# A change to a kernel

A Trainium2 kernel in raw Bass. Each change is traced through the code before it is run; then its result is given, and at the end why.

## The inputs

From the reference program:

~~~python
D_MODEL = 2048
BATCH = 1
SEQ = 256
DEPTH = 2
CHUNK = 64
Q_BLOCK = 128
MLA_HEADS = 8
MLA_Q_RANK = 512
MLA_KV_RANK = 512
MLA_NOPE = 128
MLA_ROPE = 64
MLA_V = 128
ROPE_THETA = 10000.0
GLA_HEADS = 4
GLA_DK = 128
GLA_DV = 256
GLA_GATE_RANK = 16
GLA_GATE_NORM = 16.0
SGU_BLOCK = 128
SGU_DFF = 2 * D_MODEL
SGU_HALF = SGU_DFF // 2
SGU_GROUPS = 16
SGU_GROUP_DIM = SGU_HALF // SGU_GROUPS
N_EXPERTS = 16
N_GROUPS = 4
EXPERTS_PER_GROUP = N_EXPERTS // N_GROUPS
GROUP_SCORE_K = 2
TOP_K = 2
D_EXPERT = 512
ALPHA = (2.0 * DEPTH) ** 0.25
BETA = (8.0 * DEPTH) ** -0.25
EPS = 1e-6
N_EVEN = (DEPTH + 1) // 2
N_ODD = DEPTH // 2
EVEN_WIDTHS = (MLA_Q_RANK, MLA_KV_RANK, MLA_ROPE,
               GLA_HEADS * GLA_DK, GLA_HEADS * GLA_DK, GLA_HEADS * GLA_DV,
               GLA_GATE_RANK, GLA_HEADS * GLA_DV)
EVEN_SPLITS = tuple(int(c) for c in np.cumsum(EVEN_WIDTHS)[:-1])
EVEN_IN = int(sum(EVEN_WIDTHS))
MIX_WIDTH = MLA_HEADS * MLA_V + GLA_HEADS * GLA_DV
~~~

The reference program's inputs, by name, type and shape:

~~~text
x: float32 [1, 256, 2048]
positions: int32 [1, 256]
ev_w_in: float32 [1, 2048, 4176]
ev_q_norm: float32 [1, 512]
ev_kv_norm: float32 [1, 512]
ev_w_uq: float32 [1, 512, 8, 192]
ev_w_ukv: float32 [1, 512, 8, 256]
ev_w_gk2: float32 [1, 16, 512]
ev_b_gk2: float32 [1, 512]
ev_gla_norm: float32 [1, 256]
ev_w_out: float32 [1, 2048, 2048]
od_w_in: float32 [1, 2048, 4096]
od_sgu_ln_g: float32 [1, 2048]
od_sgu_ln_b: float32 [1, 2048]
od_w_s: float32 [1, 16, 128, 128]
od_b_s: float32 [1, 16, 128]
od_w_out: float32 [1, 2048, 2048]
ln_mix_g: float32 [2, 2048]
ln_mix_b: float32 [2, 2048]
ln_ffn_g: float32 [2, 2048]
ln_ffn_b: float32 [2, 2048]
router_w: float32 [2048, 16]
router_b: float32 [16]
moe_w_gate: float32 [2, 16, 2048, 512]
moe_w_up: float32 [2, 16, 2048, 512]
moe_w_down: float32 [2, 16, 512, 2048]
~~~

## The kernel

This version passes the check below. Parts that the changes do not touch are left out, as marked.

~~~python
from contextlib import ExitStack
import numpy as np
import concourse.bass as bass
from concourse import mybir
ALU = mybir.AluOpType
ACT = mybir.ActivationFunctionType
AX_X = mybir.AxisListType.X
F32 = mybir.dt.float32
F32R = mybir.dt.float32r
I32 = mybir.dt.int32
P = 128
D = 2048
SEQ = 256
TT = SEQ // P
KT = D // P
NB = 512
NBLK = D // NB
DEPTH = 2
CHUNK = 64
HEADS, NOPE, ROPE, VD = 8, 128, 64, 128
HALF = ROPE // 2
RANK = 512
GH, GDK, GDV, GRANK = 4, 128, 256, 16
W_IN = 4176
CQ, CKV, KR, GQ, GK, GV, LR, GO = 0, 512, 1024, 1088, 1600, 2112, 3136, 3152
# ... lines 26 to 31 stand in the diff
FAR = 4096.0
C2PI_A, C2PI_B = 6.28125, 0.0019350051879882812
C2PI_C = 2 * np.pi - C2PI_A - C2PI_B
PI_IN = 3.1415925
ROUND = 12582912.0
IN0_FULL = 8
SB_IN0, SB_OUT0 = 0, 9
SB_MOE0 = SB_OUT0 + NBLK
SB_IN1 = SB_MOE0 + 3 * NEXP
SB_OUT1 = SB_IN1 + 8
SB_MOE1 = SB_OUT1 + NBLK
N_ATT_BLOCKS = 2
T_IN0, T_OUT0, T_R0, T_IN1, T_OUT1, T_R1 = range(0, 48, 8)
def land_block(sb):
# ... lines 46 to 53 stand in the diff
def constants():
    c = np.zeros((P, CW), np.float32)
    i = np.arange(P)
    def put(name, value):
        a, b = CONST[name]
        c[:, a:b] = value
    put("ident", np.eye(P))
    put("lower", i[:, None] < i[None, :])
    put("ones", 1.0)
    same = (i[:, None] // CHUNK) == (i[None, :] // CHUNK)
    put("suffix", ((i[:, None] > i[None, :]) & same) / 16.0)
    put("chunk_of", ((i[:, None] // CHUNK) == np.arange(2)[None, :]) / 16.0)
# ... lines 66 to 71 stand in the diff
FILLS = (
    [("gqT", t, "a") for t in range(TT)] + [("lrT", 0, "a")]
    + [("cqT", t, "v") for t in range(TT)] + [("ckvT", t, "v") for t in range(TT)]
    + [("krT", 0, "a")]
# ... lines 76 to 90 left out
    for _k, (_n, _i, _w) in enumerate([f for f in FILLS if f[2] == _who]):
        EMPTIED[(_n, _i)] = (_who, _k + 1)
def build(nc, A, out):
    with ExitStack() as ctx:
        def sem(name):
            return ctx.enter_context(nc.semaphore(name))
        at = [0]
        def sb(name, shape, dt=F32, offset=None):
            size = 4 * int(np.prod(shape[1:]))
            if offset is None:
                offset = at[0]
                at[0] += (size + 31) // 32 * 32
            return nc.alloc_sbuf_tensor_at(name, shape, dt, offset=base + offset)
        base = (nc.sbuf_base + 63) // 64 * 64
        w_land = sb("w_land", [P, 4, 4 * NB])
        split_at = at[0]
        w_hi = sb("w_hi", [P, 4, 4 * NB], F32R)
        w_lo = sb("w_lo", [P, 4, 4 * NB], F32R)
        X = sb("X", [P, TT, D])
        t_at = at[0]
        T_hi = sb("T_hi", [P, KT * SEQ], F32R)
        T_lo = sb("T_lo", [P, KT * SEQ], F32R)
        rows = sb("rows", [P, 2, D])
        const = sb("const", [P, CW])
        rw_hi = sb("rw_hi", [P, KT, NEXP], F32R)
# ... lines 116 to 125 stand in the diff
        x_hi = T_hi[:, :].rearrange("p (a d) -> p a d", a=TT)
        x_lo = T_lo[:, :].rearrange("p (a d) -> p a d", a=TT)
        def cst(name, n=P):
            a, b = CONST[name]
            return const[0:n, a:b]
        ident = cst("ident")
# ... lines 132 to 143 left out
        def over(name, shape, where=o):
            t = sb(name, shape, offset=where[0])
            where[0] += 4 * int(np.prod(shape[1:]))
            return t
# ... lines 148 to 169 left out
        rtmp = over("rtmp", [P, 2, HEADS, HALF], o2)
        assert o2[0] <= t_at + 2 * 4 * KT * SEQ
        o3 = [b_at]
        def moe_buf(name, shape, dt=F32):
            t = sb(name, shape, dt, offset=o3[0])
            o3[0] += (4 * int(np.prod(shape[1:])) + 31) // 32 * 32
# ... lines 176 to 202 stand in the diff
        stats = small[:, 0:TT * 4 * 6].rearrange("p (a n s) -> p a n s", a=TT, n=4)
        meanvar = small[:, 48:52].rearrange("p (a s) -> p a s", a=TT)
        inv_var = small[:, 52:54]
        rstd = small[:, 54:56]
        shift = small[:, 56:58]
        bank = [ctx.enter_context(nc.psum_tensor(f"bank{i}", [P, NB], F32)) for i in range(8)]
        const_in, x_in, rows_in, ws_in = sem("const_in"), sem("x_in"), sem("rows_in"), sem("ws_in")
# ... lines 210 to 225 left out
        logits_done, sigm_done, sel_ready, rank_done, rank_ready, flag_ready, x_scaled = (sem(n) for n in (
            "logits_done", "sigm_done", "sel_ready", "rank_done", "rank_ready", "flag_ready", "x_scaled"))
        sgu_filled, sgu_out, wsT_copied, wsT_ready, v_ready, moe_over = (sem(n) for n in (
            "sgu_filled", "sgu_out", "wsT_copied", "wsT_ready", "v_ready", "moe_over"))
        chain_a, chain_v = sem("chain_a"), sem("chain_v")
        class Stream:
            def __init__(self, tag):
# ... lines 233 to 242 stand in the diff
                self.pt_fill, self.pt_done = s("pt_fill"), s("pt_done")
                self.y_hi_done, self.y_lo_done, self.scat_fill = s("y_hi_done"), s("y_lo_done"), s("scat_fill")
                self.acc0_done, self.acc_done = s("acc0_done"), s("acc_done")
        main = Stream("")
        overflow = [Stream(f"over{layer}_") for layer in range(DEPTH)]
        landed = main.landed
        def ge(eng, s, value):
            if not (isinstance(value, int) and value <= 0):
                eng.wait_ge(s, value)
# ... lines 252 to 270 left out
        def hi(j, n=NB):
            return w_hi[:, j, 0:4 * n].rearrange("p (c n) -> p c n", c=4)
        def lo(j, n=NB):
            return w_lo[:, j, 0:4 * n].rearrange("p (c n) -> p c n", c=4)
# ... lines 275 to 287 left out
        def _(sp):
            sp.dma_start(X[:, 0, :], x_v[:, 0, :]).then_inc(x_in, 16)
            sp.dma_start(X[:, 1, :], x_v[:, 1, :]).then_inc(x_in, 16)
            def load(lb, j, src, s=main, n=NB):
                sp.dma_start(land(j, n), src).then_inc(s.landed[j], 16)
            for j in range(4):
# ... lines 294 to 304 stand in the diff
                [w_ukv[:, :, 0:4, 0:NOPE], w_ukv[:, :, 4:8, 0:NOPE], w_ukv[:, :, 0:4, NOPE:], w_ukv[:, :, 4:8, NOPE:]],
            )
# ... lines 307 to 313 stand in the diff
                        sp.dma_start(w_land[0:GRANK, 0, 0:NB], A["ev_w_gk2"][0]).then_inc(landed[0], 16)
                        sp.dma_start(w_land[GRANK:GRANK + 1, 0, 0:NB], A["ev_b_gk2"]).then_inc(bias_in, 16)
                        continue
                    src = att_units[b][j]
                    heads = src.shape[2]
                    sp.dma_start(w_land[:, j, :].rearrange("p (c h d) -> p c h d", c=4, h=heads), src) \
                        .then_inc(landed[j], 16)
            for b in range(NBLK):
                for j in range(4):
# ... lines 323 to 354 stand in the diff
            for k in range(TT * NBLK):
                a, n = k // NBLK, k % NBLK
                sp.wait_ge(x_ready, 3 * TT * NBLK + k + 1)
                sp.dma_start(out_v[:, a, n * NB:(n + 1) * NB], X[:, a, n * NB:(n + 1) * NB]).then_inc(out_stored, 16)
            sp.wait_ge(out_stored, 16 * TT * NBLK)
        @block.gpsimd
        def _(pool):
            for dst, src in ((const[:], A["const"]), (rw_land[:], A["router_w"].rearrange("(p t) e -> p t e", t=KT)),
# ... lines 363 to 367 left out
                pool.dma_start(dst, src, allow_slow_non_contiguous=True).then_inc(const_in, 16)
            def load_rows(g, b, n):
                if n:
# ... lines 371 to 394 stand in the diff
                        ins = pool.tensor_scalar(X[:, a, :], X[:, a, :], ALPHA, None, ALU.mult)
                    ins.then_inc(x_scaled, 1)
                over_experts(pool, body)
# ... lines 398 to 417 stand in the diff
        def _(pe):
            def three(dst, hi_l, lo_l, hi_r, lo_r, start, stop):
                pe.matmul(dst, hi_l, hi_r, start=start, stop=False)
                pe.matmul(dst, hi_l, lo_r, start=False, stop=False)
                return pe.matmul(dst, lo_l, hi_r, start=False, stop=stop)
            def transposes(t0, src, ready):
                for g in range(8):
# ... lines 425 to 427 left out
                        pe.wait_ge(t_low, t0 + g - 1)
                    for c in range(4):
                        ins = pe.transpose(bank[4 + g % 2][:, c * P:(c + 1) * P], src(a, 4 * q + c), ident)
# ... lines 431 to 437 stand in the diff
                            ins = three(bank[2 * pair + a][:, 0:n], xT_hi[:, t, a * P:(a + 1) * P],
                                        xT_lo[:, t, a * P:(a + 1) * P], hi(j, n)[:, c, :], lo(j, n)[:, c, :],
                                        t == 0, t == KT - 1)
                    ins.then_inc(main.used, 1)
            pe.wait_ge(const_in, 16 * 7)
# ... lines 443 to 570 left out
            for i in range(6):
# ... lines 572 to 576 left out
                for k in range(per):
                    h = h0 + k
                    dst = b[:, k * keys:(k + 1) * keys]
# ... lines 580 to 582 left out
            for i in range(6):
                b = begin("pT", i)
                pe.wait_ge(p_ready, 1 if i < 2 else 2)
                for k in range(4):
                    if i < 2:
                        src = S0[:, 4 * i + k, :]
                    else:
                        m = 4 * (i - 2) + k
                        src = S1[:, m // 2, (m % 2) * P:(m % 2 + 1) * P]
# ... lines 592 to 613 left out
            def route_tokens(layer):
# ... lines 615 to 639 left out
                sel = route[:, 15]
                for a in range(TT):
                    dst = bank[6][:, 64 + 32 * a:64 + 32 * a + NEXP]
                    if a:
                        pe.matmul(dst, cst("ones"), sel[:, 0, :], start=True, stop=False)
                    pe.matmul(dst, cst("lower"), sel[:, a, :], start=a == 0, stop=True)
# ... lines 646 to 662 stand in the diff
                for a in range(TT):
                    pe.matmul(bank[6 + a][:], placeT[:, a * P:(a + 1) * P], y_hi[:, half, :], start=True, stop=False)
# ... lines 665 to 727 stand in the diff
            pe.wait_ge(t_low, T_IN1 + 8)
            gemm_block(SB_IN1, 0)
            gemm_block(SB_IN1 + 1, 1)
            with pe.Fori(1, 4) as i:
# ... lines 732 to 741 left out
            pe.transpose(bank[6][:, 0:GROUPS], bs[:, :], const[0:GROUPS, 0:GROUPS]).then_inc(sgu_filled, 1)
# ... lines 743 to 759 left out
        def _(act):
            chain = Chain(act, chain_a)
            def split(sb, lb, s=main, n=NB, js=range(4)):
                for j in js:
                    act.wait_ge(s.landed[j], 16 * (lb + 1))
                    ge(act, s.used, 4 * (sb - 1) + j + 1)
                    act.copy(w_hi[:, j, 0:4 * n], w_land[:, j, 0:4 * n]).then_inc(s.hi_done, 1)
            def transposed(t0, dst):
                for g in range(8):
                    act.wait_ge(t_filled, t0 + g + 1)
                    act.copy(dst(g), bank[4 + g % 2][:].rearrange("p (c s) -> p c s", c=4)).then_inc(t_high, 1)
# ... lines 771 to 782 left out
            act.wait_ge(const_in, 16 * 7)
            act.copy(rw_hi[:], rw_land[:]).then_inc(rw_high, 1)
# ... lines 785 to 789 left out
            def in0_out(b, half, n=NB):
                act.wait_ge(main.used, 4 * b + 4)
                act.copy(H[:, 0, bass.ds(b * NB, n)], bank[2 * half][:, 0:n]).then_inc(gemm_out_a, 1)
# ... lines 793 to 850 left out
            for a in range(TT):
                v = H[:, a, GO:W_IN]
                act.activation(v, v, ACT.Silu).then_inc(go_silu, 1)
# ... lines 854 to 865 left out
            for i in range(6):
                b = filled("s", i)
                if i < 2:
                    dst = S0[:, 4 * i:4 * i + 4, :]
                else:
                    dst = S1[:, 2 * (i - 2):2 * (i - 2) + 2, :]
# ... lines 872 to 875 left out
            for i in range(6):
                b = filled("pT", i)
                if i < 2:
                    dst = pT0[:, 4 * i:4 * i + 4, :]
                else:
                    dst = pT1[:, 2 * (i - 2):2 * (i - 2) + 2, :, :].rearrange("p h k s -> p (h k) s")
# ... lines 882 to 885 left out
            def experts(s, sb0, e0, lb0):
                split(sb0, lb0, s)
                for q in range(4):
                    tokens_out(s, e0, q)
                def body(e, first, last):
                    E, B, L = e0 + e, sb0 + 3 * e, lb0 + 3 * e
# ... lines 892 to 905 stand in the diff
                    split(B + 2, L + 2, s, js=[3])
                    for n in range(4):
                        act.wait_ge(s.used, 4 * B + 8 + n + 1)
                        ge(act, s.scat_fill, 4 * E + n - 1)
                        act.copy(y_hi[:, n % 2, :], bank[2 + n % 2][:]).then_inc(s.y_hi_done, 1)
                        if not last:
                            split(B + 3, L + 3, s, js=[n])
                over_experts(act, body)
            def tokens_out(s, E, q):
                act.wait_ge(s.xg_fill_h, 4 * E + q + 1)
                act.copy(xg_hi[:, 4 * q:4 * q + 4, :], bank[4][:].rearrange("p (c s) -> p c s", c=4)) \
                    .then_inc(s.xg_out_h, 1)
            def moe(layer):
                layer_norm((0, 3)[layer])
                for k in range(TT * NBLK):
                    a, n = k // NBLK, k % NBLK
                    act.wait_ge(x_ready, 16 * layer + k + 1)
                    act.copy(x_hi[:, a, n * NB:(n + 1) * NB], X[:, a, n * NB:(n + 1) * NB]).then_inc(x_high, 1)
                transposed((T_R0, T_R1)[layer], lambda g: rt_hi[:, g % 2])
                for a in range(TT):
                    act.wait_ge(logits_done, 2 * layer + a + 1)
                    act.activation(route[:, 0, a, :], bank[6 + a][:, 0:NEXP], ACT.Sigmoid).then_inc(sigm_done, 1)
                sb0 = (SB_MOE0, SB_MOE1)[layer]
                experts(main, sb0, layer * NEXP, land_block(sb0))
                act.wait_ge(flag_ready, layer + 1)
                many = act.value_load(flag[0:1, layer:layer + 1])
                with act.If(many > CAP):
                    act.wait_ge(main.used, 4 * (sb0 + 3 * NEXP))
                    act.wait_ge(main.scat_fill, 4 * NEXP * (layer + 1))
# ... lines 935 to 940 left out
            def in1_out(b, half):
                act.wait_ge(main.used, 4 * (SB_IN1 + b) + 4)
# ... lines 943 to 960 left out
            act.copy(bsT[:], bank[6][:, 0:GROUPS]).then_inc(wsT_copied, 1)
            transposed(T_OUT1, xT_group)
            for b in range(1, NBLK):
                split(SB_OUT1 + b, land_block(SB_OUT1 + b))
            moe(1)
        @block.vector
        def _(dve):
# ... lines 968 to 976 stand in the diff
                    dve.tensor_tensor(low(g), bank[4 + g % 2][:].rearrange("p (c s) -> p c s", c=4), high(g),
                                      ALU.subtract).then_inc(t_low, 1)
            def group_of(x):
# ... lines 980 to 982 left out
            def layer_norm(k, x, signal):
# ... lines 984 to 997 left out
                for m in range(TT * NBLK + 1):
                    if m < TT * NBLK:
                        v, g, _ = views[m]
                        dve.wait_ge(ln_scaled, TT * NBLK * k + m + 1)
                        chain(dve.tensor_tensor(v, v, g, ALU.mult))
                    if m:
                        v, _, b = views[m - 1]
                        dve.wait_ge(chain_v, chain.n - (1 if m < TT * NBLK else 0))
                        dve.tensor_tensor(v, v, b, ALU.add).then_inc(signal, 1)
                dve.wait_ge(signal, {0: 8, 1: 16, 2: 8, 3: 24, 4: 32}[k])
                dve.sem_inc(rows_used, 1)
            dve.wait_ge(const_in, 16 * 7)
# ... lines 1010 to 1012 left out
                chain(dve.tensor_scalar(ropet[:, 2, a, :], cst("inv_freq"), posf[:, a:a + 1], None, ALU.mult))
# ... lines 1014 to 1035 left out
            dve.tensor_tensor(rw_lo[:], rw_land[:], rw_hi[:], ALU.subtract).then_inc(rw_split, 1)
            transposed(T_IN0, group_of(xT_hi), group_of(xT_lo))
            split(0)
            def in0_out(b, half, n=NB):
                dve.wait_ge(main.used, 4 * b + 4)
                dve.tensor_copy(H[:, 1, bass.ds(b * NB, n)], bank[2 * half + 1][:, 0:n]).then_inc(gemm_out_v, 1)
# ... lines 1042 to 1068 left out
            dve.tensor_tensor(kr_rot[:, :, HALF:ROPE], ropet[:, 2], ropet[:, 3], ALU.add).then_inc(kr_rotated, 1)
# ... lines 1070 to 1084 left out
            for a in range(TT):
# ... lines 1086 to 1089 left out
                dve.sem_inc(logg_ready, 1)
            for a in range(TT):
# ... lines 1092 to 1103 left out
                dve.tensor_tensor(qrr[:, a, :, HALF:ROPE], rtmp[:, 0], rtmp[:, 1], ALU.add).then_inc(qr_rotated, 1)
# ... lines 1105 to 1166 left out
            def out_projection(sb0, ev0):
                for b in range(NBLK):
                    if b + 1 < NBLK:
                        split(sb0 + b + 1)
                    dve.wait_ge(main.used, 4 * (sb0 + b) + 4)
# ... lines 1172 to 1181 left out
            def route_tokens(layer):
                r = [route[:, i] for i in range(16)]
                score, biased, ing, e1, oh1, masked, sel = r[0], r[1], r[2], r[3], r[4], r[5], r[15]
# ... lines 1185 to 1187 left out
                def step(ins):
                    chain(ins)
                    chain.wait()
# ... lines 1191 to 1223 left out
                chain(dve.tensor_tensor(sel, oh1, r[10], ALU.add))
                chain.wait()
                dve.sem_inc(sel_ready, 1)
                tt(r[12], score, sel, ALU.mult)
                step(dve.tensor_reduce(one[3], r[12], AX_X, ALU.add))
                step(dve.reciprocal(one[4], one[3]))
# ... lines 1230 to 1239 stand in the diff
                    .then_inc(s.xg_out_l, 1)
            def experts(s, sb0, e0):
                split(sb0, s)
                for q in range(4):
                    tokens_out(s, e0, q)
                def add(E, n):
                    m = 4 * E + n
                    dve.wait_ge(s.scat_fill, m + 1)
# ... lines 1248 to 1271 stand in the diff
                        tokens_out(s, E + 1, 3)
                    split(B + 2, s, js=[3])
                    dve.wait_ge(s.cur_v, E + 1)
                    for n in range(4):
                        dve.wait_ge(s.y_hi_done, 4 * E + n + 1)
                        dve.tensor_tensor(y_lo[:, n % 2, :], bank[2 + n % 2][:], y_hi[:, n % 2, :], ALU.subtract) \
                            .then_inc(s.y_lo_done, 1)
                        if n:
                            add(E, n - 1)
                        if not last:
                            split(B + 3, s, js=[n])
                    add(E, 3)
                over_experts(dve, body)
            def moe(layer):
                layer_norm((0, 3)[layer], X, x_ready)
                for k in range(TT * NBLK):
# ... lines 1288 to 1290 left out
                    dve.tensor_tensor(x_lo[:, a, v], X[:, a, v], x_hi[:, a, v], ALU.subtract).then_inc(x_low, 1)
# ... lines 1292 to 1295 left out
                dve.wait_ge(flag_ready, layer + 1)
                many = dve.value_load(flag[0:1, layer:layer + 1])
                with dve.If(many > CAP):
                    dve.wait_ge(main.acc_done, 4 * NEXP * (layer + 1))
                    experts(overflow[layer], 0, 0)
                    dve.wait_ge(overflow[layer].acc_done, 4 * NEXP)
                    dve.wait_ge(overflow[layer].acc0_done, 4 * NEXP)
                dve.wait_ge(main.acc_done, 4 * NEXP * (layer + 1))
                dve.wait_ge(main.acc0_done, 4 * NEXP * (layer + 1))
                dve.sem_inc(moe_over, 1)
# ... lines 1306 to 1351 left out
~~~

## The check

Each version is built for the chip and then run in the instruction-level simulator with its race detector on. The run must end, and the outputs must be finite and agree with the reference within bounds. A version can fail by a data race, a semaphore race, a deadlock, NaN or inf, wrong values, a read of memory that it has not written, or a refusal by the build. The simulator fills memory that was never written with NaN and refuses most reads of bytes that still belong to an earlier tile.

## Change 1, to the kernel above

~~~diff
--- before.py
+++ after.py
@@ -26,6 +26,8 @@
 GROUPS = 16
 NEXP, NGRP, EPG, DEXP = 16, 4, 4, 512
 CAP = 128
+PACK = CAP // 2
+POOL_SLOT = 3
 ALPHA = (2.0 * DEPTH) ** 0.25
 EPS = 1e-6
 BIG = 3.0e38
@@ -46,8 +48,8 @@
     return sb + (N_ATT_BLOCKS if sb >= SB_OUT0 else 0)
 CONST = {}
 _at = 0
-for _n, _w in [("ident", P), ("lower", P), ("ones", P), ("suffix", P), ("chunk_of", 2), ("iota0", P), ("iota1", P),
-               ("inv_freq", HALF), ("four", NGRP), ("sixteen", NEXP)]:
+for _n, _w in [("ident", P), ("lower", P), ("ones", P), ("suffix", P), ("chunk_of", 2), ("iota0", P), ("iota1", P), ("pair", P),
+               ("inv_freq", HALF), ("four", NGRP), ("sixteen", NEXP), ("powers", NEXP)]:
     CONST[_n] = (_at, _at + _w)
     _at += _w
 CW = _at
@@ -66,6 +68,8 @@
     put("iota0", i[None, :])
     put("iota1", CAP + i[None, :])
     put("inv_freq", (np.float32(1) / (10000.0 ** (np.arange(0, ROPE, 2) / ROPE)).astype(np.float32))[None, :])
+    put("pair", (i[:, None] % PACK) == (i[None, :] % PACK))
+    put("powers", (2.0 ** np.arange(NEXP))[None, :])
     put("four", (NGRP - np.arange(NGRP))[None, :])
     put("sixteen", (NEXP - np.arange(NEXP))[None, :])
     return c
@@ -116,10 +120,12 @@
         rw_lo = sb("rw_lo", [P, KT, NEXP], F32R)
         rbias = sb("rbias", [P, NEXP])
         gains = sb("gains", [P, 2, 4])
+        gn_at = at[0]
         gnorm = sb("gnorm", [P, GDV])
         small = sb("small", [P, 160])
         flag = sb("flag", [P, DEPTH], I32)
-        flagf = sb("flagf", [P, DEPTH])
+        pack_bits = sb("pack_bits", [P, DEPTH], I32)
+        flagf = sb("flagf", [P, 2, DEPTH])
         b_at = at[0]
         xT_hi = T_hi[:, :].rearrange("p (t s) -> p t s", t=KT)
         xT_lo = T_lo[:, :].rearrange("p (t s) -> p t s", t=KT)
@@ -176,27 +182,30 @@
             return t
         xg_hi = moe_buf("xg_hi", [P, KT, CAP], F32R)
         xg_lo = moe_buf("xg_lo", [P, KT, CAP], F32R)
-        hT_hi = moe_buf("hT_hi", [P, 4, CAP], F32R)
-        hT_lo = moe_buf("hT_lo", [P, 4, CAP], F32R)
-        hid = moe_buf("hid", [P, DEXP])
-        gsil = moe_buf("gsil", [P, DEXP])
+        hT = moe_buf("hT", [P, 4, 2 * CAP], F32R)
+        hT_hi, hT_lo, hT_pack = hT[:, :, 0:CAP], hT[:, :, CAP:2 * CAP], hT[:, :, PACK:PACK + CAP]
+        gate_sb = moe_buf("gate_sb", [P, DEXP])
+        up_sb = moe_buf("up_sb", [P, DEXP])
+        gsil, hid = gate_sb, up_sb
+        y_at = o3[0]
         y_hi = moe_buf("y_hi", [P, 2, NB], F32R)
         y_lo = moe_buf("y_lo", [P, 2, NB], F32R)
         place_r = moe_buf("place_r", [P, TT, CAP], F32R)
         place = moe_buf("place", [P, TT, CAP])
         placeT = moe_buf("placeT", [P, SEQ], F32R)
-        route = moe_buf("route", [P, 16, TT, NEXP])
-        rank = moe_buf("rank", [P, TT, NEXP])
+        route = sb("route", [P, 16, TT, NEXP], offset=y_at)
+        rank = moe_buf("rank", [P, 2, TT, NEXP])
+        packed = moe_buf("packed", [P, NEXP])
         comb = moe_buf("comb", [P, TT, NEXP])
-        cur = moe_buf("cur", [P, 3, TT])
+        cur = moe_buf("cur", [P, 5, TT])
         rt_hi = sb("rt_hi", [P, 2, 4, P], F32R, offset=b_at)
         rt_lo = sb("rt_lo", [P, 2, 4, P], F32R, offset=b_at + 4096)
         o4 = [b_at]
         UV = over("UV", [P, TT, 2 * D], o4)
         U, V = UV[:, :, 0:D], UV[:, :, D:2 * D]
         ws = over("ws", [P, GROUPS, P], o4)
-        bs = over("bs", [GROUPS, P], o4)
-        bsT = over("bsT", [P, GROUPS], o4)
+        bs = sb("bs", [GROUPS, P], offset=gn_at)
+        bsT = sb("bsT", [P, GROUPS], offset=gn_at + 512)
         wsT = sb("wsT", [P, GROUPS, P], offset=t_at)
         end = max(st_at + 400, o3[0], o4[0])
         assert base + end <= nc.sbuf_usable_end, (base + end, nc.sbuf_usable_end)
@@ -233,10 +242,12 @@
                 def s(name):
                     return sem(tag + name)
                 self.landed = [s(f"landed{j}") for j in range(4)]
-                self.hi_done, self.lo_done, self.used = s("hi_done"), s("lo_done"), s("used")
+                self.hi_done, self.used = s("hi_done"), s("used")
+                self.lo_done = [s(f"lo_done{j}") for j in range(4)]
                 self.xg_fill_h, self.xg_fill_l = s("xg_fill_h"), s("xg_fill_l")
                 self.xg_out_h, self.xg_out_l = s("xg_out_h"), s("xg_out_l")
-                self.silu_done, self.h_done, self.hT_fill = s("silu_done"), s("h_done"), s("hT_fill")
+                self.g_out, self.u_out, self.gT_fill = s("g_out"), s("u_out"), s("gT_fill")
+                self.silu_done, self.h_done = s("silu_done"), s("h_done")
                 self.hT_hi_done, self.hT_lo_done = s("hT_hi_done"), s("hT_lo_done")
                 self.cur_ready, self.cur_seen, self.cur_v = s("cur_ready"), s("cur_seen"), s("cur_v")
                 self.place_ready, self.place_r_ready = s("place_ready"), s("place_r_ready")
@@ -294,11 +305,11 @@
                 load(0, j, w_in0[:, 4 * j:4 * j + 4, 0:NB])
             with sp.Fori(1, IN0_FULL) as b:
                 for j in range(4):
-                    sp.wait_ge(main.lo_done, 4 * (b - 1) + j + 1)
+                    sp.wait_ge(main.lo_done[j], b)
                     load(b, j, w_in0[:, 4 * j:4 * j + 4, bass.ds(b * NB, NB)])
             tail = W_IN - IN0_FULL * NB
             for j in range(4):
-                sp.wait_ge(main.lo_done, 4 * (IN0_FULL - 1) + j + 1)
+                sp.wait_ge(main.lo_done[j], IN0_FULL)
                 load(IN0_FULL, j, w_in0[:, 4 * j:4 * j + 4, IN0_FULL * NB:W_IN], n=tail)
             att_units = (
                 [None, w_uq[:, :, :, NOPE:NOPE + ROPE], w_uq[:, :, 0:4, 0:NOPE], w_uq[:, :, 4:8, 0:NOPE]],
@@ -307,7 +318,7 @@
             for b in range(2):
                 for j in range(4):
                     if b == 0:
-                        sp.wait_ge(main.lo_done, 4 * IN0_FULL + j + 1)
+                        sp.wait_ge(main.lo_done[j], IN0_FULL + 1)
                     else:
                         sp.wait_ge(att_filled, FILL_AT[(("z", 1), ("qr", 1), ("qn", 1), ("qn", 3))[j]] + 1)
                     if b == 0 and j == 0:
@@ -323,32 +334,34 @@
                     if b == 0:
                         sp.wait_ge(att_filled, FILL_AT[(("kn", 1), ("kn", 3), ("v", 1), ("v", 3))[j]] + 1)
                     else:
-                        sp.wait_ge(main.lo_done, 4 * (SB_OUT0 + b - 1) + j + 1)
+                        sp.wait_ge(main.lo_done[j], SB_OUT0 + b)
                     load(0, j, w_out0[j // 2, :, 4 * (j % 2):4 * (j % 2) + 4, b * NB:(b + 1) * NB])
             def experts(layer, s, sb0):
                 def body(e, first, last):
                     for part in range(3):
                         for j in range(4):
                             if not (first and part == 0 and sb0 == 0):
-                                sp.wait_ge(s.lo_done, 4 * (sb0 + 3 * e + part - 1) + j + 1)
+                                sp.wait_ge(s.lo_done[j], sb0 + 3 * e + part)
                             load(0, j, moe_src(layer, e, part, j), s)
                 over_experts(sp, body)
             def overflow_pass(layer):
                 sp.wait_ge(flag_ready, layer + 1)
                 many = sp.value_load(flag[0:1, layer:layer + 1])
                 with sp.If(many > CAP):
-                    sp.wait_ge(main.lo_done, 4 * ((SB_MOE0, SB_MOE1)[layer] + 3 * NEXP))
+                    for j in range(4):
+                        sp.wait_ge(main.lo_done[j], (SB_MOE0, SB_MOE1)[layer] + 3 * NEXP)
                     experts(layer, overflow[layer], 0)
-                    sp.wait_ge(overflow[layer].lo_done, 4 * 3 * NEXP)
+                    for j in range(4):
+                        sp.wait_ge(overflow[layer].lo_done[j], 3 * NEXP)
             experts(0, main, SB_MOE0)
             overflow_pass(0)
             with sp.Fori(0, 8) as b:
                 for j in range(4):
-                    sp.wait_ge(main.lo_done, 4 * (SB_IN1 + b - 1) + j + 1)
+                    sp.wait_ge(main.lo_done[j], SB_IN1 + b)
                     load(0, j, w_in1[:, 4 * j:4 * j + 4, bass.ds(b * NB, NB)])
             for b in range(NBLK):
                 for j in range(4):
-                    sp.wait_ge(main.lo_done, 4 * (SB_OUT1 + b - 1) + j + 1)
+                    sp.wait_ge(main.lo_done[j], SB_OUT1 + b)
                     load(0, j, w_out1[:, 4 * j:4 * j + 4, b * NB:(b + 1) * NB])
             experts(1, main, SB_MOE1)
             overflow_pass(1)
@@ -371,24 +384,39 @@
                     pool.wait_ge(rows_used, n)
                 pool.dma_start(rows[:, 0, :], g.partition_broadcast(P)).then_inc(rows_in, 16)
                 pool.dma_start(rows[:, 1, :], b.partition_broadcast(P)).then_inc(rows_in, 16)
-            def experts(layer, s, e0, iota):
+            def split(sb, s=main, n=NB):
+                j = POOL_SLOT
+                pool.wait_ge(s.hi_done, 4 * sb + j + 1)
+                pool.tensor_tensor(w_lo[:, j, 0:4 * n], w_land[:, j, 0:4 * n], w_hi[:, j, 0:4 * n], ALU.subtract) \
+                    .then_inc(s.lo_done[j], 1)
+            def experts(layer, s, sb0, e0, iota):
                 def one_hot(e, dst, ready, col, count):
-                    pool.tensor_copy(cur[:, col, :], rank[:, :, bass.ds(e, 1)].rearrange("p a o -> p (a o)")) \
+                    kinds = 2 if s is main and dst is place else 1
+                    pool.tensor_copy(cur[:, col:col + kinds, :].rearrange("p k a -> p (k a)"),
+                                     rank[:, 0:kinds, :, bass.ds(e, 1)].rearrange("p k a o -> p (k a o)")) \
                         .then_inc(s.cur_ready, 1)
                     pool.wait_ge(s.cur_ready, count)
                     pool.sem_inc(s.cur_seen, 1)
-                    for a in range(TT):
-                        ins = pool.tensor_scalar(dst[:, a, :], cst(iota), cur[:, col, a:a + 1], None, ALU.is_equal)
+                    for k in range(kinds):
+                        cols = slice(k * PACK, CAP if k == kinds - 1 else PACK)
+                        for a in range(TT):
+                            ins = pool.tensor_scalar(dst[:, a, cols], cst(iota)[:, cols],
+                                                     cur[:, col + k, a:a + 1], None, ALU.is_equal)
                     ins.then_inc(ready, 1)
                 def body(e, first, last):
-                    E = e0 + e
+                    E, B = e0 + e, sb0 + 3 * e
                     ge(pool, s.pt_fill, E)
                     one_hot(e, place, s.place_ready, 0, 2 * E + 2)
-                    if last:
-                        return
-                    pool.wait_ge(s.xg_fill_l, 4 * (E + 1))
-                    one_hot(e + 1, place_r, s.place_r_ready, 1, 2 * E + 3)
-                one_hot(0, place_r, s.place_r_ready, 1, 2 * e0 + 1)
+                    if not last:
+                        pool.wait_ge(s.xg_fill_h, 4 * (E + 1))
+                        pool.wait_ge(s.xg_fill_l, 4 * (E + 1))
+                        one_hot(e + 1, place_r, s.place_r_ready, 2, 2 * E + 3)
+                    split(B + 1, s)
+                    split(B + 2, s)
+                    if not last:
+                        split(B + 3, s)
+                one_hot(0, place_r, s.place_r_ready, 2, 2 * e0 + 1)
+                split(sb0, s)
                 if s is main:
                     pool.wait_ge(t_filled, (T_R0, T_R1)[layer] + 8)
                     for a in range(TT):
@@ -398,20 +426,30 @@
             def moe(layer):
                 pool.wait_ge(rank_ready, layer + 1)
                 pool.wait_ge(flag_ready, layer + 1)
-                experts(layer, main, layer * NEXP, "iota0")
+                experts(layer, main, (SB_MOE0, SB_MOE1)[layer], layer * NEXP, "iota0")
                 many = pool.value_load(flag[0:1, layer:layer + 1])
                 with pool.If(many > CAP):
                     pool.wait_ge(main.scat_fill, 4 * NEXP * (layer + 1))
-                    experts(layer, overflow[layer], 0, "iota1")
+                    experts(layer, overflow[layer], 0, 0, "iota1")
             load_rows(A["ln_mix_g"][0:1], A["ln_mix_b"][0:1], 0)
+            pool.wait_ge(const_in, 16 * 7)
+            with pool.Fori(0, IN0_FULL) as b:
+                split(b)
+            split(IN0_FULL, n=W_IN - IN0_FULL * NB)
+            for b in range(NBLK):
+                split(SB_OUT0 + b)
             load_rows(A["ln_ffn_g"][0:1], A["ln_ffn_b"][0:1], 1)
-            pool.wait_ge(const_in, 16 * 7)
             moe(0)
             load_rows(A["od_sgu_ln_g"], A["od_sgu_ln_b"], 2)
             pool.wait_ge(moe_over, 1)
             pool.dma_start(ws[:], A["od_w_s"][0].rearrange("g i j -> i g j")).then_inc(ws_in, 16)
             pool.dma_start(bs[:], A["od_b_s"][0]).then_inc(ws_in, 16)
+            with pool.Fori(0, 8) as b:
+                split(SB_IN1 + b)
+            split(SB_OUT1)
             load_rows(A["ln_mix_g"][1:2], A["ln_mix_b"][1:2], 3)
+            for b in range(1, NBLK):
+                split(SB_OUT1 + b)
             load_rows(A["ln_ffn_g"][1:2], A["ln_ffn_b"][1:2], 4)
             moe(1)
         @block.tensor
@@ -431,7 +469,7 @@
                     ins.then_inc(t_filled, 1)
             def gemm_block(sb, pair, n=NB):
                 for j in range(4):
-                    pe.wait_ge(main.lo_done, 4 * sb + j + 1)
+                    pe.wait_ge(main.lo_done[j], sb + 1)
                     for a in range(TT):
                         for c in range(4):
                             t = 4 * j + c
@@ -646,17 +684,25 @@
                 for a in range(TT):
                     ins = pe.matmul(bank[6][:, 128:128 + NEXP], cst("ones"), sel[:, a, :], start=a == 0, stop=a == 1)
                 ins.then_inc(rank_done, 1)
-            def gather(s, E, groups):
-                for g in groups:
-                    part, q = g % 2, g // 2
-                    src = (x_hi, x_lo)[part]
-                    ge(pe, (s.xg_out_h, s.xg_out_l)[part], 4 * E + q)
-                    for c in range(4):
-                        t = 4 * q + c
-                        for a in range(TT):
-                            ins = pe.matmul(bank[4 + part][:, c * P:(c + 1) * P], src[:, a, t:D:KT], place_r[:, a, :],
-                                            start=a == 0, stop=a == TT - 1)
-                    ins.then_inc((s.xg_fill_h, s.xg_fill_l)[part], 1)
+            def gather(s, E, qs, pack):
+                for q in qs:
+                    ge(pe, s.xg_out_h, 4 * E + q)
+                    ge(pe, s.xg_out_l, 4 * E + q)
+                    for part, src in enumerate((x_hi, x_lo)):
+                        for c in range(4):
+                            t = 4 * q + c
+                            if pack:
+                                dst = bank[4][:, c * P + part * PACK:c * P + (part + 1) * PACK]
+                            else:
+                                dst = bank[4 + part][:, c * P:(c + 1) * P]
+                            for a in range(TT):
+                                ins = pe.matmul(dst, src[:, a, t:D:KT], place_r[:, a, 0:PACK if pack else CAP],
+                                                start=a == 0, stop=a == TT - 1)
+                            if part and c == 2 and pack:
+                                ins.then_inc(s.xg_fill_l, 1)
+                        if part == 0 and not pack:
+                            ins.then_inc(s.xg_fill_h, 1)
+                    ins.then_inc(s.xg_fill_h if pack else s.xg_fill_l, 1)
             def scatter(s, m, half):
                 pe.wait_ge(s.y_lo_done, m + 1)
                 ge(pe, s.acc_done, m)
@@ -665,63 +711,90 @@
                     ins = pe.matmul(bank[6 + a][:], placeT[:, a * P:(a + 1) * P], y_lo[:, half, :],
                                     start=False, stop=True)
                 ins.then_inc(s.scat_fill, 1)
-            def experts(layer, s, sb0, e0):
+            def experts(layer, s, sb0, e0, bits):
+                def either(e, step):
+                    if bits is None:
+                        step(False)
+                        return
+                    with pe.If(((bits >> e) & 1) == 1):
+                        step(True)
+                    with pe.Else():
+                        step(False)
                 pe.wait_ge(s.place_r_ready, e0 + 1)
-                gather(s, e0, range(8))
+                either(0, lambda pack: gather(s, e0, range(4), pack))
                 def body(e, first, last):
                     E, B = e0 + e, sb0 + 3 * e
-                    for part in range(2):
-                        if part == 0:
-                            pe.wait_ge(s.xg_out_h, 4 * (E + 1))
-                            pe.wait_ge(s.xg_out_l, 4 * (E + 1))
-                            ge(pe, s.h_done, E)
-                        for j in range(4):
-                            pe.wait_ge(s.lo_done, 4 * (B + part) + j + 1)
-                            for c in range(4):
-                                t = 4 * j + c
-                                ins = three(bank[part][:], xg_hi[:, t, :], xg_lo[:, t, :], hi(j)[:, c, :],
-                                            lo(j)[:, c, :], t == 0, t == KT - 1)
-                            ins.then_inc(s.used, 1)
-                            if part == 0 and j == 0 and not first:
-                                scatter(s, 4 * E - 1, 1)
+                    pe.wait_ge(s.xg_out_h, 4 * (E + 1))
+                    pe.wait_ge(s.xg_out_l, 4 * (E + 1))
+                    ge(pe, s.h_done, E)
+                    def gate_up(pack):
+                        for part in range(2):
+                            for j in range(4):
+                                pe.wait_ge(s.lo_done[j], B + part + 1)
+                                for c in range(4):
+                                    t = 4 * j + c
+                                    if pack:
+                                        pe.matmul(bank[part][:], xg_hi[:, t, :], hi(j)[:, c, :],
+                                                  start=t == 0, stop=False)
+                                        ins = pe.matmul(bank[part][:], xg_hi[:, t, :], lo(j)[:, c, :],
+                                                        start=False, stop=t == KT - 1)
+                                    else:
+                                        ins = three(bank[part][:], xg_hi[:, t, :], xg_lo[:, t, :], hi(j)[:, c, :],
+                                                    lo(j)[:, c, :], t == 0, t == KT - 1)
+                                ins.then_inc(s.used, 1)
+                                if part == 0 and j == 0 and not first:
+                                    scatter(s, 4 * E - 1, 1)
+                    either(e, gate_up)
                     pe.wait_ge(s.place_ready, E + 1)
                     for a in range(TT):
                         ins = pe.transpose(bank[2][:, a * P:(a + 1) * P], place[:, a, :], ident)
                     ins.then_inc(s.pt_fill, 1)
                     if not last:
                         pe.wait_ge(s.place_r_ready, E + 2)
-                        gather(s, E + 1, range(4))
-                    pe.wait_ge(s.h_done, E + 1)
-                    for c in range(4):
-                        ins = pe.transpose(bank[3][:, c * P:(c + 1) * P], hid[:, c:DEXP:4], ident)
-                    ins.then_inc(s.hT_fill, 1)
+                        either(e + 1, lambda pack: gather(s, E + 1, range(0, 2), pack))
+                    def turn(pack):
+                        for part, (src, out_sem) in enumerate(((gate_sb, s.g_out), (up_sb, s.u_out))):
+                            pe.wait_ge(out_sem, E + 1)
+                            for c in range(4):
+                                ins = pe.matmul(bank[part][:, c * P:(c + 1) * P], src[:, c:DEXP:4],
+                                                cst("pair") if pack else ident, start=True, stop=True)
+                            ins.then_inc(s.gT_fill, 1)
+                    either(e, turn)
                     if not last:
-                        gather(s, E + 1, range(4, 8))
-                    for n in range(4):
-                        pe.wait_ge(s.lo_done, 4 * (B + 2) + n + 1)
-                        if n == 0:
-                            pe.wait_ge(s.hT_lo_done, E + 1)
-                            pe.wait_ge(s.pt_done, E + 1)
-                        if n >= 2:
-                            pe.wait_ge(s.y_lo_done, 4 * E + n - 1)
-                        for c in range(4):
-                            ins = three(bank[2 + n % 2][:], hT_hi[:, c, :], hT_lo[:, c, :], hi(n)[:, c, :],
-                                        lo(n)[:, c, :], c == 0, c == 3)
-                        ins.then_inc(s.used, 1)
-                        if n:
-                            scatter(s, 4 * E + n - 1, (n - 1) % 2)
+                        either(e + 1, lambda pack: gather(s, E + 1, range(2, 4), pack))
+                    def down(pack):
+                        for n in range(4):
+                            pe.wait_ge(s.lo_done[n], B + 3)
+                            if n == 0:
+                                pe.wait_ge(s.hT_lo_done, E + 1)
+                                pe.wait_ge(s.pt_done, E + 1)
+                            if n >= 2:
+                                pe.wait_ge(s.y_lo_done, 4 * E + n - 1)
+                            for c in range(4):
+                                y = bank[2 + n % 2][:]
+                                if pack:
+                                    pe.matmul(y, hT_pack[:, c, :], hi(n)[:, c, :], start=c == 0, stop=False)
+                                    ins = pe.matmul(y, hT_pack[:, c, :], lo(n)[:, c, :], start=False, stop=c == 3)
+                                else:
+                                    ins = three(y, hT_hi[:, c, :], hT_lo[:, c, :], hi(n)[:, c, :],
+                                                lo(n)[:, c, :], c == 0, c == 3)
+                            ins.then_inc(s.used, 1)
+                            if n:
+                                scatter(s, 4 * E + n - 1, (n - 1) % 2)
+                    either(e, down)
                     if last:
                         scatter(s, 4 * E + 3, 1)
                 over_experts(pe, body)
             def moe(layer):
                 route_tokens(layer)
                 pe.wait_ge(x_low, 8 * (layer + 1))
-                experts(layer, main, (SB_MOE0, SB_MOE1)[layer], layer * NEXP)
                 pe.wait_ge(flag_ready, layer + 1)
+                bits = pe.value_load(pack_bits[0:1, layer:layer + 1])
+                experts(layer, main, (SB_MOE0, SB_MOE1)[layer], layer * NEXP, bits)
                 many = pe.value_load(flag[0:1, layer:layer + 1])
                 with pe.If(many > CAP):
                     pe.wait_ge(main.acc_done, 4 * NEXP * (layer + 1))
-                    experts(layer, overflow[layer], 0, 0)
+                    experts(layer, overflow[layer], 0, 0, None)
             moe(0)
             transposes(T_IN1, lambda a, t: X[:, a, t:D:KT],
                        lambda a, q: pe.wait_ge(x_ready, 8 + 4 * (a + 1)))
@@ -892,14 +965,16 @@
                     split(B + 1, L + 1, s)
                     split(B + 2, L + 2, s, js=range(3))
                     act.wait_ge(s.used, 4 * B + 8)
-                    act.activation(gsil[:], bank[0][:], ACT.Silu).then_inc(s.silu_done, 1)
+                    act.copy(gate_sb[:], bank[0][:]).then_inc(s.g_out, 1)
                     act.wait_ge(s.pt_fill, E + 1)
                     act.copy(placeT[:], bank[2][:, 0:SEQ]).then_inc(s.pt_done, 1)
                     if not last:
                         tokens_out(s, E + 1, 0)
                         tokens_out(s, E + 1, 1)
-                    act.wait_ge(s.hT_fill, E + 1)
-                    act.copy(hT_hi[:], bank[3][:].rearrange("p (c s) -> p c s", c=4)).then_inc(s.hT_hi_done, 1)
+                    act.wait_ge(s.gT_fill, 2 * E + 1)
+                    act.activation(gsil[:], bank[0][:], ACT.Silu).then_inc(s.silu_done, 1)
+                    act.wait_ge(s.h_done, E + 1)
+                    act.copy(hT_hi, hid[:].rearrange("p (c s) -> p c s", c=4)).then_inc(s.hT_hi_done, 1)
                     if not last:
                         tokens_out(s, E + 1, 2)
                         tokens_out(s, E + 1, 3)
@@ -968,9 +1043,11 @@
             chain = Chain(dve, chain_v)
             def split(sb, s=main, n=NB, js=range(4)):
                 for j in js:
+                    if j == POOL_SLOT:
+                        continue
                     dve.wait_ge(s.hi_done, 4 * sb + j + 1)
                     dve.tensor_tensor(w_lo[:, j, 0:4 * n], w_land[:, j, 0:4 * n], w_hi[:, j, 0:4 * n], ALU.subtract) \
-                        .then_inc(s.lo_done, 1)
+                        .then_inc(s.lo_done[j], 1)
             def transposed(t0, high, low):
                 for g in range(8):
                     dve.wait_ge(t_high, t0 + g + 1)
@@ -1230,10 +1307,19 @@
                 tt(comb[:], r[12], one[4].to_broadcast([P, TT, NEXP]), ALU.mult)
                 step(dve.tensor_scalar(r[13], sel, -FAR, FAR, ALU.mult, ALU.add))
                 dve.wait_ge(rank_done, layer + 1)
-                step(dve.tensor_reduce(flagf[:, layer:layer + 1], bank[6][:, 128:128 + NEXP], AX_X, ALU.max))
-                dve.tensor_copy(flag[:, layer:layer + 1], flagf[:, layer:layer + 1]).then_inc(flag_ready, 1)
+                counts = bank[6][:, 128:128 + NEXP]
+                step(dve.tensor_scalar(packed[:], counts, float(PACK), None, ALU.is_le))
+                step(dve.tensor_tensor(e1[:, 0, :], packed[:], cst("powers"), ALU.mult))
+                chain(dve.tensor_reduce(flagf[:, 0, layer:layer + 1], counts, AX_X, ALU.max))
+                step(dve.tensor_reduce(flagf[:, 1, layer:layer + 1], e1[:, 0, :], AX_X, ALU.add))
+                chain(dve.tensor_copy(flag[:, layer:layer + 1], flagf[:, 0, layer:layer + 1]))
+                step(dve.tensor_copy(pack_bits[:, layer:layer + 1], flagf[:, 1, layer:layer + 1]))
                 got = bank[6][:, 64:128].rearrange("p (a e) -> p a e", a=TT)[:, :, 0:NEXP]
-                dve.tensor_tensor(rank[:], got, r[13], ALU.add).then_inc(rank_ready, 1)
+                step(dve.tensor_tensor(rank[:, 0], got, r[13], ALU.add))
+                step(dve.scalar_tensor_tensor(rank[:, 1], packed[:].unsqueeze(1).to_broadcast([P, TT, NEXP]),
+                                              float(PACK), rank[:, 0], ALU.mult, ALU.add))
+                dve.sem_inc(flag_ready, 1)
+                dve.sem_inc(rank_ready, 1)
             def tokens_out(s, E, q):
                 dve.wait_ge(s.xg_fill_l, 4 * E + q + 1)
                 dve.tensor_copy(xg_lo[:, 4 * q:4 * q + 4, :], bank[5][:].rearrange("p (c s) -> p c s", c=4)) \
@@ -1248,24 +1334,27 @@
                     ge(dve, s.acc_done, m - 3)
                     for a in range(TT):
                         v = X[:, a, n * NB:(n + 1) * NB]
-                        ins = dve.scalar_tensor_tensor(v, bank[6 + a][:], cur[:, 2, a:a + 1], v, ALU.mult, ALU.add)
+                        ins = dve.scalar_tensor_tensor(v, bank[6 + a][:], cur[:, 4, a:a + 1], v, ALU.mult, ALU.add)
                         if a == 0:
                             ins.then_inc(s.acc0_done, 1)
                     ins.then_inc(s.acc_done, 1)
                 def body(e, first, last):
                     E, B = e0 + e, sb0 + 3 * e
                     ge(dve, s.acc_done, 4 * E)
-                    dve.tensor_copy(cur[:, 2, :], comb[:, :, bass.ds(e, 1)].rearrange("p a o -> p (a o)")) \
+                    dve.tensor_copy(cur[:, 4, :], comb[:, :, bass.ds(e, 1)].rearrange("p a o -> p (a o)")) \
                         .then_inc(s.cur_v, 1)
                     split(B + 1, s)
                     split(B + 2, s, js=range(3))
-                    dve.wait_ge(s.silu_done, E + 1)
-                    dve.tensor_tensor(hid[:], gsil[:], bank[1][:], ALU.mult).then_inc(s.h_done, 1)
+                    dve.wait_ge(s.used, 4 * B + 8)
+                    dve.tensor_copy(up_sb[:], bank[1][:]).then_inc(s.u_out, 1)
                     if not last:
                         tokens_out(s, E + 1, 0)
                         tokens_out(s, E + 1, 1)
+                    dve.wait_ge(s.silu_done, E + 1)
+                    dve.wait_ge(s.gT_fill, 2 * E + 2)
+                    dve.tensor_tensor(hid[:], gsil[:], bank[1][:], ALU.mult).then_inc(s.h_done, 1)
                     dve.wait_ge(s.hT_hi_done, E + 1)
-                    dve.tensor_tensor(hT_lo[:], bank[3][:].rearrange("p (c s) -> p c s", c=4), hT_hi[:],
+                    dve.tensor_tensor(hT_lo, hid[:].rearrange("p (c s) -> p c s", c=4), hT_hi,
                                       ALU.subtract).then_inc(s.hT_lo_done, 1)
                     if not last:
                         tokens_out(s, E + 1, 2)
~~~

### Trace

1. The hunks in order.
 - Constants: `PACK=64`, `POOL_SLOT=3`; const gains `pair` (128) and `powers` (16), so CW goes 822 to 966.
 - SBUF: `gn_at`, `pack_bits`, wider `flagf`; `hT` merges two buffers; `gsil, hid = gate_sb, up_sb`; `route` is laid at `y_at`; `rank`, `cur` grow; `packed` new; `bs`, `bsT` go into `gnorm`.
 - Semaphores: `lo_done` becomes four; `g_out`, `u_out`, `gT_fill` added; `hT_fill` removed.
 - SP: waits on `lo_done[j]`. Pool: takes slot 3 of every split, and two-kind one-hots.
 - PE: `pack_bits` branches, packed gather in bank 4, `turn` in banks 0 and 1, packed down.
 - ACT, DVE: copies to `gate_sb`/`up_sb`, Silu after the turn, rank and pack bits.

2. Space in bytes. Three weight buffers 98304, X 16384, T pair 32768, rows 16384: 163840. const 966*4=3864, padded 3872; rw pair 2048; rbias 64; gains 32; gnorm 1024; small 640; flag, pack_bits, flagf 96. So `b_at` is 171616. UV 32768 plus ws 8192 ends at 212576; before, 171008+41536=212544. Net growth on that arm is 32 bytes, against 212992 (208 KiB), less a `base` that is not printed. The MoE arm ends at about 36.4 KB past `b_at`, which is smaller. The arm `st_at + 400` is in left-out lines and cannot be formed. No refusal follows from printed lines.

3. Does `route` (2048 bytes at `y_at`) clash with `y_hi`? ACT first writes `y_hi` after `s.used` of the down stage; PE reaches that after `flag_ready`, incremented after DVE's last `step` waits. PE's own reads of `sel` precede `rank_done`, which DVE awaits. In layer 1 `route` lies on V of a=1 (offset 24576). Sigmoid waits `logits_done`, downstream of the out projection, which comes after the matmuls that read V. Ordered both ways.

4. `bs` occupies 512 bytes at `gn_at`, `bsT` the next 64, inside the 1024 of `gnorm`. The DMA comes after `pool.wait_ge(moe_over, 1)`, far past the layer-0 GLA norm.

5. `lo_done` arithmetic. Old `4*(b-1)+j+1` means slot j split b times; new is `lo_done[j] >= b`. Block 0 needs none; tail `IN0_FULL`=8; attention 9=`IN0_FULL + 1`; `SB_OUT0 + b` at b=1 is 10. Experts: `sb0+3e+part`, at e=0 part=0 equal to 13 blocks. PE: `sb + 1`. Each semaphore has one incrementing engine, DVE for j<3 and Pool for 3. The counts agree.

6. Does Pool split every block? IN0 0..7 and 8, OUT0 four, `split(sb0)`, then B+1, B+2, B+3 per expert except no B+3 when last: 48 per layer. IN1 eight, OUT1 one then three. Complete.

7. Can Pool block? OUT0 splits stand before `load_rows(..., 1)`, whose `rows_used` 1 needs the LN after the out projection. `load_rows(..., 3)` waits for LN 2, which of Pool's splits needs only the eight IN1 blocks, already done; `load_rows(..., 4)` follows the last OUT1 split. In expert E=0: `place` goes at once, gather of E=0 gives xg_fill 4, then place_r for E=1, then split(B+1). PE's up stage needs that split, and nothing Pool waited on needs the up stage. Split(B+2) needs ACT's `js=[3]`, after `hT_hi_done`, which depends on `turn` and not on lo slot 3. PE meets lo slot 3 only at n=3. Middle trip E=5: `pt_fill` 5 came in expert 4 and xg_fill 24 before expert 4's down. Last: E=15 returns no place_r and no B+3. No cycle.

8. Pool's w_lo write: PE's readers of the old slot are covered because ACT's hi copy waits `s.used` first and Pool waits `hi_done`. Question: `split_at` suggests attention buffers overlie w_hi/w_lo, and for SB_OUT0 the wait `4*8+j+1` is satisfied early; formerly DVE's own order also protected w_lo. Slot 3 lies at split_at+57344..65536. The buffers there, `rw_land`'s place, and ACT's call of split(SB_OUT0) are left out, so this stays open.

9. Packed gather: bank 4 columns `c*P + part*64`, 64 wide, cover all 512. Each group closes at a=1 before the next starts; `first_mm` clears bits of the bank, not data (the Trainium skill's PSUM page), so finished columns survive. `xg_fill_l` is raised at part 1, c=2, to let DVE copy bank 5, which PE does not write in this branch. Bank 5 was filled by the router transposes, so the copy is stale but written, and `xg_lo` is unused when packed. Both branches give one increment of each per q. Pool waits both fills before rewriting place_r, so the c=3 matmul is covered.

10. Packed mathematics. Rows 0..63 hold x_hi·W, rows 64..127 x_lo·W; `pair` sums rows equal modulo 64 into duplicated columns. `hT_pack` is columns 64..191: hi of the duplicate, then lo of tokens 0..63. y rows p and p+64 must be added. `place` columns 0..63 match rank, columns 64..127 match `rank[:, 1]` = rank+64 when packed, rank otherwise. Scatter therefore adds both halves. Overflow has kinds 1, slice 0..128, bits None. FAR ranks stay at 4096 or above. Counts at or below 64 select packing; the power sum, at most 65535, is exact in fp32.

11. `turn` and aliases. PE overwrites bank 0 after `g_out`, bank 1 after `u_out`. ACT overwrites gate_sb with Silu after gT_fill 2E+1, the gate matmuls' end. DVE overwrites up_sb after 2E+2. hT_hi follows `h_done`, hT_lo follows `hT_hi_done`. For E+1, ACT's gate_sb copy comes after its own `h_done` wait, and DVE's up_sb copy after `hT_hi_done`; PE's gate waits `h_done` E, which covers both bank readers. Gather q=3 needs tokens_out(E+1,2), which follows the turn. It closes without a cycle.

12. cur: columns 0..1 for place, 2 for place_r, 4 for DVE; five allocated. cur_ready goes 1, 2, 3 ... 32, then 33 in layer 1. Rewriting cols 0..1 waits `pt_fill`, rewriting col 2 waits xg fills. The source `p k a o` strides 32,16,1 merge.

13. Legality: Pool operands are all SBUF; `is_le` on PSUM counts is DVE with one PSUM input; matmul pairs are fp32 with fp32 or F32R with F32R. `(bits >> e) & 1` on a PE register is a builder matter that no line decides.

14. Weighing: no fault follows from printed lines. The riskiest new access is Pool's slot-3 `w_lo` write; inside the steady loops `pool.wait_ge(s.hi_done, 4 * sb + j + 1)` closes it, with only its first use after attention resting on unprinted lines. A data race there is the main alternative. The forecast is a pass.

Verdict before the run: it passes the check (chance of passing: 70 in 100).

### Result

The version passed the check.

## Why change 1 passed

A near version deadlocked:

~~~text
DeadlockException: Deadlock detected!
simulate(): machine quiescent with 15 timeline(s) still parked — deadlock:
  Core 0: PE waits for PL, PL waits for ACT, ACT waits for PE.
  The program has branches, so an instruction said to be still to come may never run.
  Core 0: PE is stuck at I-3128 (RegisterAlu, just after kernel.py:750): place_r_ready (Sem182)
~~~

From that version to this one:

~~~diff
--- before.py
+++ after.py
@@ -408,12 +408,12 @@
                     ge(pool, s.pt_fill, E)
                     one_hot(e, place, s.place_ready, 0, 2 * E + 2)
+                    if not last:
+                        pool.wait_ge(s.xg_fill_h, 4 * (E + 1))
+                        pool.wait_ge(s.xg_fill_l, 4 * (E + 1))
+                        one_hot(e + 1, place_r, s.place_r_ready, 2, 2 * E + 3)
                     split(B + 1, s)
                     split(B + 2, s)
-                    if last:
-                        return
-                    pool.wait_ge(s.xg_fill_h, 4 * (E + 1))
-                    pool.wait_ge(s.xg_fill_l, 4 * (E + 1))
-                    one_hot(e + 1, place_r, s.place_r_ready, 2, 2 * E + 3)
-                    split(B + 3, s)
+                    if not last:
+                        split(B + 3, s)
                 one_hot(0, place_r, s.place_r_ready, 2, 2 * e0 + 1)
                 split(sb0, s)
~~~

The riskiest point is Pool's order inside one expert. `split(B + 2, s)` waits for slot 3's `hi_done`. ACT raises that in `split(B + 2, L + 2, s, js=[3])`, after its token copies for E+1 and its waits on `gT_fill` and `h_done`. All of these need PE to pass `pe.wait_ge(s.place_r_ready, E + 2)`, which stands before the gather for E+1 and before `turn`.

So `one_hot(e + 1, place_r, s.place_r_ready, 2, 2 * E + 3)` must come ahead of that split, and here it does. Its own waits are safe: `xg_fill_h` and `xg_fill_l` at `4 * (E + 1)` count expert E's gather, issued before the body for the first expert of a pass and before the previous expert's down stage for the others.

The near version ran both splits first. Its message matches: PE parked on `place_r_ready` waits for Pool, Pool for ACT, ACT for PE. The message does not name the other two waits. Likely, already at E=0, they are Pool on `hi_done` for B+2 and ACT on `xg_fill_h` in `tokens_out(s, E + 1, 0)`. The rule comes from the code: three in-order streams whose waits form a cycle.

On a chip. No chip run of this version is shown, and a pass in the simulator leaves that open.

The trace in hindsight. The forecast was right. Step 7 decided it: it sets place_r ahead of `split(B+1)` and shows that Pool's earlier waits do not need the up stage.

One clause there is false: split(B+2) "depends on `turn` and not on lo slot 3". `turn` waits for `g_out` and `u_out`, both after `used` reaches 4B+8, so PE has already needed `lo_done[3]` at B+2, supplied by Pool's `split(B + 1, s)`. Only block B+2's own slot 3 is not needed; the next sentence, "PE meets lo slot 3 only at n=3", likewise holds for that block alone, since the gate and up stages wait on `lo_done[3]` at j=3. The step also leaves out `place_r_ready` E+2 before `turn`, the edge on which the near version hung.

Steps 2 and 8 left doubts on unprinted lines. The build settles the space limit; the pass settles the `w_lo` race for the checker only. Step 13's `(bits >> e) & 1` built.

To carry over. When part of a job moves to another in-order engine, list every wait it brings and check that anything that engine must signal earlier in the same trip is issued before a wait whose producer depends on that signal.
